# A change to a kernel

A Trainium2 kernel in Tile. Each change is traced through the code before it is run; then its result is given, and at the end why.

## The inputs

From the reference program:

~~~python
D_MODEL = 1024
BATCH = 1
SEQ = 256
DEPTH = 2
CTX_LEN = 256
GRID_W = 64
ROPE_BASE = 10000.0
EPS = 1e-6
HALF = 0.5
N_MOD = 9
D_FF = 2816
A_HEADS = 4
A_DK = 32
A_DV = 64
A_CHUNK = 64
B_HEADS = 6
B_Q_RANK = 256
B_KV_RANK = 128
B_NOPE = 64
B_ROPE = 32
B_DV = 64
B_DQK = B_NOPE + B_ROPE
B_SCALE = B_DQK ** -0.5
DENSE_QBLOCK = 128
C_HEADS = 6
C_KV_HEADS = 2
C_GROUP = C_HEADS // C_KV_HEADS
C_DH = 64
C_SCALE = C_DH ** -0.5
WINDOW = 128
C_BLOCK = 128
IN_SIZES = (A_HEADS * A_DK, A_HEADS * A_DK, A_HEADS * A_DV, A_HEADS * A_DV, 4 * A_HEADS,
            B_Q_RANK, B_KV_RANK, B_ROPE,
            C_HEADS * C_DH, C_KV_HEADS * C_DH, C_KV_HEADS * C_DH)
D_IN = sum(IN_SIZES)
MIX_WIDTH = A_HEADS * A_DV + B_HEADS * B_DV + C_HEADS * C_DH
kernel_name = "hybrid_mlstm_mla_swa_macaron_dit"
_drawn_inputs = setup_inputs
def setup_inputs(seed: int = 0) -> dict:
    key = jax.random.key(seed)
    ks = iter(jax.random.split(key, 32))
    f32 = jnp.float32
    def nrm(shape, fan_in, scale=1.0):
        return jax.random.normal(next(ks), shape, f32) * (scale * fan_in ** -0.5)
    def gain(shape):
        return 1.0 + 0.05 * jax.random.normal(next(ks), shape, f32)
    fbias = jnp.linspace(3.0, 6.0, A_HEADS, dtype=f32)
    zb = jnp.zeros((A_HEADS,), f32)
    gate_base = jnp.concatenate([zb, fbias, zb, fbias])
    return {
        'x': jax.random.normal(next(ks), (BATCH, SEQ, D_MODEL), f32),
        'c': jax.random.normal(next(ks), (BATCH, D_MODEL), f32),
        'ctx': jax.random.normal(next(ks), (BATCH, CTX_LEN, D_MODEL), f32),
        'c_ctx': jax.random.normal(next(ks), (D_MODEL,), f32),
        'ada_w': nrm((DEPTH, D_MODEL, N_MOD * D_MODEL), D_MODEL, 0.5),
        'ada_b': 0.02 * jax.random.normal(next(ks), (DEPTH, N_MOD * D_MODEL), f32),
        'norm_g': gain((DEPTH, 3, D_MODEL)),
        'ffn1_wi': nrm((DEPTH, D_MODEL, 2 * D_FF), D_MODEL),
        'ffn1_wo': nrm((DEPTH, D_FF, D_MODEL), D_FF),
        'ffn2_wi': nrm((DEPTH, D_MODEL, 2 * D_FF), D_MODEL),
        'ffn2_wo': nrm((DEPTH, D_FF, D_MODEL), D_FF),
        'w_in': nrm((DEPTH, D_MODEL, D_IN), D_MODEL),
        'w_out': nrm((DEPTH, MIX_WIDTH, D_MODEL), MIX_WIDTH),
        'mlstm_gate_b': gate_base[None, :] + 0.1 * jax.random.normal(next(ks), (DEPTH, 4 * A_HEADS), f32),
        'mlstm_out_norm': gain((DEPTH, A_HEADS * A_DV)),
        'mla_cq_norm': gain((DEPTH, B_Q_RANK)),
        'mla_ckv_norm': gain((DEPTH, B_KV_RANK)),
        'mla_w_uq': nrm((DEPTH, B_Q_RANK, B_HEADS * B_DQK), B_Q_RANK),
        'mla_w_ukv': nrm((DEPTH, B_KV_RANK, B_HEADS * (B_NOPE + B_DV)), B_KV_RANK),
        'mla_q_norm': gain((DEPTH, B_DQK)),
        'mla_k_norm': gain((DEPTH, B_DQK)),
        'gqa_q_norm': gain((DEPTH, C_DH)),
        'gqa_k_norm': gain((DEPTH, C_DH)),
        'gqa_sink': 0.5 * jax.random.normal(next(ks), (DEPTH, C_HEADS), f32),
    }
def setup_inputs(seed=0):
    import zlib
    import numpy as np
    out = dict(_drawn_inputs(seed))
    spreads = {}
    factors = {'mlstm_out_norm': 8.0,
     'mla_cq_norm': 8.0,
     'mla_ckv_norm': 8.0,
     'mla_q_norm': 8.0,
     'mla_k_norm': 8.0,
     'gqa_q_norm': 8.0,
     'gqa_k_norm': 8.0,
     'gqa_sink': 8.0}
    for name, (base, spread) in spreads.items():
        noise = np.random.default_rng([zlib.crc32(name.encode()), seed]).standard_normal(out[name].shape)
        drawn = base * np.exp(spread * noise) if base else spread * noise
        out[name] = jnp.asarray(drawn.astype(out[name].dtype))
    for name, factor in factors.items():
        out[name] = (out[name] * factor).astype(out[name].dtype)
    return out
~~~

## The kernel

This version passes the check below. Parts that the changes do not touch are left out, as marked.

~~~python
from contextlib import ExitStack
import numpy as np
import concourse.bass as bass
import concourse.bacc as bacc
import concourse.tile as tile
from concourse import mybir
from concourse.bass_utils import run_bass_kernel_spmd
F32 = mybir.dt.float32
F32R = mybir.dt.float32r
AF = mybir.ActivationFunctionType
ALU = mybir.AluOpType
AX = mybir.AxisListType
P = 128
D = 1024
KT = D // P
SEQ = 256
CTX = 256
NT = CTX + SEQ
DEPTH = 2
DFF = 2816
NJ = DFF // P
EPS = 1e-6
GROUPS = [[5, 5], [5, 5], [2]]
WCH = {"k1": 304, "cq": 256, "o": 256, "k2": 256, "v": 256, "q1": 256, "q2": 256}
B_SCALE = 96 ** -0.5
# ... lines 26 to 35 stand in the diff
    def __init__(self, b, l, i, s, h):
        self.b, self.l, self.i, self.s, self.h = b, l, i, s, h
        self.u = slice(s * 256, s * 256 + 256)
        self.sqs = []
    def begin(self):
        p, self.b.phase = self.b.phase, f"norm{self.l}{self.i}{self.s}"
        return p
    def sq(self, kt):
        b, nc, p = self.b, self.b.nc, self.begin()
        t = b.a2([P, 256])
        nc.scalar.activation(t, b.x[kt][:, self.u], AF.Square)
        if kt in (0, *range(NPOOL, KT)):
            self.sqs.append(t)
        else:
            nc.gpsimd.tensor_tensor(self.sqs[0], self.sqs[0], t, op=ALU.add)
        b.phase = p
    def stats(self):
        b, p = self.b, self.begin()
        self.R = b.ps((P, 258), "sc" if self.s else "hold")
        for tt in range(2):
            for t in self.sqs:
                b.mm(self.R[:, 256 + tt:257 + tt], t[:, tt * P:(tt + 1) * P], b.ones, t is self.sqs[0],
                     t is self.sqs[-1])
        self.r = b.sm(2)
        b.rsqrt(self.r, self.R[:, 256:258], 1.0 / D, 2)
        b.phase = p
    def bcast(self):
        b, p = self.b, self.begin()
        for tt in range(2):
            b.mm(self.R[:, tt * P:(tt + 1) * P], self.r[:, tt:tt + 1].to_broadcast([P, P]), b.ident, True, True)
        b.phase = p
# ... lines 67 to 70 left out
        b.phase = p
class Builder:
    def __init__(self, tc, a, es):
# ... lines 74 to 79 left out
        self.raw_p = pool("raw_p", 3)
        self.w4_p = pool("w4_p", 10)
# ... lines 82 to 85 left out
        self.psum = {t: pool("ps_" + t, n, space=bass.MemoryType.PSUM)
                     for t, n in (("sc", 3), ("tr", 2), ("ps", 2), ("hold", 1))}
        self.n = 0
        self.phase = "s"
        self.flip = 0
    def nm(self, s):
        self.n += 1
        return f"{s}_{self.n}"
    def raw(self, shape):
        return self.raw_p.tile(shape, F32, tag="raw", name=self.nm("raw"))
    def w4(self, shape, dt=F32):
        return self.w4_p.tile(shape, dt, tag="w4", name=self.nm("w4"))
    def h2(self, shape, dt=F32):
        return self.h_p.tile(shape, dt, tag="h2", name=self.nm("h2"))
    def big(self, shape, dt=F32):
        return self.big_p.tile(shape, dt, tag="big", name=self.nm("big"))
    def a2(self, shape, dt=F32):
        return self.a2_p.tile(shape, dt, tag="a2", name=self.nm("a2"))
    def lt(self, shape, nm):
        return self.lay_p.tile(shape, F32, tag=nm, name=self.nm(nm))
    def sm(self, n):
        return self.sm_p.tile([P, 32], F32, tag="sm", name=self.nm("sm"))[:, :n]
    def ps(self, shape=(P, 512), tag="ps"):
        return self.psum[tag].tile(list(shape), F32, tag=tag, name=self.nm(tag))
    def lazy(self, f):
# ... lines 111 to 129 stand in the diff
        self.flip ^= 1
        if self.flip:
            self.nc.vector.tensor_copy(out, in_)
        else:
            self.nc.scalar.activation(out, in_, AF.Copy)
    def mm(self, out, lhsT, rhs, start, stop):
        self.nc.tensor.matmul(out, lhsT, rhs, start=start, stop=stop)
    def mm3(self, out, wh, wl, xh, xl, first, last):
        self.mm(out, wh, xh, first, False)
        self.mm(out, wh, xl, False, False)
        self.mm(out, wl, xh, False, last)
    def split(self, raw, alloc, shape, pool=False):
        nc = self.nc
        h = alloc(shape, F32R)
        l = alloc(shape, F32R)
        nc.scalar.activation(h, raw, AF.Copy)
# ... lines 146 to 150 left out
    def setup(self):
        nc, a, c = self.nc, self.a, self.const
        self.cT = c.tile([P, KT, 2], F32, name="cT")
        self.dma(self.cT, a["cT"])
        self.xx = c.tile([P, KT, NT], F32, name="xx")
        self.x = [self.xx[:, kt, :] for kt in range(KT)]
        self.ident = c.tile([P, P], F32, name="ident")
        for s in range(2):
            for k in range(0, KT, 4):
                self.dma(self.xx[:, k:k + 4, s * 256:s * 256 + 256], a["xT"][s, k:k + 4].rearrange("k p t -> p k t"))
            if s == 0:
                self.dma(self.ident, a["ident"])
# ... lines 163 to 172 left out
        self.csil = self.a2([P, KT, 32])
        nc.vector.memset(self.csil, 0.0)
        nc.scalar.activation(self.csil[:, :, 0:2], self.cT, AF.Silu)
# ... lines 176 to 192 left out
    def ada_block(self, blk, w):
        nc = self.nc
        self.phase = "ada_b"
        acc = self.ps((P, 260))
        for hf in range(2):
            for k in range(4):
                nc.tensor.matmul(acc[32 * k:32 * k + 32, 0:256], self.csil[:, 4 * hf + k, :], w[:, 4 * hf + k, :],
                                 start=hf == 0, stop=hf == 1, tile_position=(0, 32 * k))
        ev = self.a2([P, 2, P])
        nc.scalar.activation(ev.rearrange("p a b -> p (a b)"), acc[:, 0:256], AF.Copy)
        for m in range(2):
            self.mm(acc[:, 256 + 2 * m:258 + 2 * m], ev[:, m, :], self.sel, True, True)
        mod = self.mod[0]
        for m in range(2):
            cc = m * KT + blk
            nc.vector.tensor_scalar(mod[:, :, cc], acc[:, 256 + 2 * m:258 + 2 * m], self.ada_b[:, 0, cc:cc + 1], None,
                                    op0=ALU.add)
        nc.vector.tensor_scalar(self.amul[0][:, :, 0, blk], mod[:, :, KT + blk], 1.0, self.norm_g[:, 0, 0, blk:blk + 1],
                                op0=ALU.add, op1=ALU.mult)
    def ada_begin(self):
        self.phase = "ada_c"
        self.cb = {}
        for s in range(2):
            for hf in range(2):
                t = self.cb[s, hf] = self.a2([P, 512])
                self.dma(t, self.a["crow"][s:s + 1, hf * 512:hf * 512 + 512].to_broadcast([P, 512]))
                self.nc.scalar.activation(t, t, AF.Silu)
    def ada_steps(self, l, m):
        nc = self.nc
        st = {}
        def step(kt, hf):
            self.phase = f"ada{l}"
            if kt + hf == 0:
                st["p"] = self.sm(32).rearrange("p (s h k) -> p s h k", s=2, h=2)
            w = self.a2([P, 512])
            self.dma(w, self.a["ada_t"][l * 9 + m - 2, kt, hf])
            for s in range(2):
                nc.vector.tensor_tensor_reduce(out=w if s else self.junk, in0=w, in1=self.cb[s, hf], scale=1.0,
                                               scalar=0.0, op0=ALU.mult, op1=ALU.add,
                                               accum_out=st["p"][:, s, hf, kt:kt + 1])
            if kt < KT - 1 or hf == 0:
# ... lines 234 to 236 left out
            nc.vector.tensor_tensor(p[:, :, 0, :], p[:, :, 0, :], p[:, :, 1, :], op=ALU.add)
            cs = slice(m * KT, (m + 1) * KT)
            for s in range(2):
                dst = self.mod[l][:, s, cs]
                nc.vector.tensor_tensor(dst, p[:, s, 0, :], self.ada_b[:, l, cs], op=ALU.add)
                if kind == 1:
                    nc.vector.scalar_tensor_tensor(self.amul[l][:, s, i, :], dst, 1.0, self.norm_g[:, l, i, :],
                                                   op0=ALU.add, op1=ALU.mult)
                elif kind == 2:
                    nc.vector.tensor_scalar(self.gate[l][:, s, i, :], dst, 1.0 if i == 1 else 0.5, None, op0=ALU.mult)
        return [lambda kt=kt, hf=hf: step(kt, hf) for kt in range(KT) for hf in range(2)]
    def rsqrt(self, out, src, mul, n):
        nc = self.nc
        nc.vector.tensor_scalar(out, src, mul, EPS, op0=ALU.mult, op1=ALU.add)
        nc.gpsimd.tensor_tensor(out, out, self.nhalf[:, :n], op=ALU.pow)
    def modulate(self, l, i, s, kt, R, hh, hl):
        nc = self.nc
        self.phase = f"norm{l}{i}{s}"
        u = slice(s * 256, s * 256 + 256)
        t = self.a2([P, 256])
        sh = self.mod[l][:, s, 3 * i * KT + kt:3 * i * KT + kt + 1]
        nc.vector.scalar_tensor_tensor(t, self.x[kt][:, u], self.amul[l][:, s, i, kt:kt + 1], R,
                                       op0=ALU.mult, op1=ALU.mult)
        if kt % 2 == 0:
            nc.scalar.activation(hh[kt][:, u], t, AF.Identity, bias=sh)
            nc.vector.scalar_tensor_tensor(hl[kt][:, u], t, sh, hh[kt].bitcast(F32)[:, u],
                                           op0=ALU.add, op1=ALU.subtract)
        else:
            nc.scalar.activation(t, t, AF.Identity, bias=sh)
            nc.scalar.activation(hh[kt][:, u], t, AF.Copy)
            nc.gpsimd.tensor_tensor(hl[kt][:, u], t, hh[kt].bitcast(F32)[:, u], op=ALU.subtract)
    def norm_first(self):
        nc = self.nc
        self.phase = "norm000"
        st = [self.ps((P, 1), t) for t in ("tr", "tr", "sc", "sc")]
        R = self.ps(tag="hold")
        Rs = self.a2([P, NT])
        qs = []
        for s in range(2):
            u = slice(s * 256, s * 256 + 256)
            q0, q1 = self.w4([P, 4, 256]), self.w4([P, 4, 256])
            qs.append(q0)
            nc.scalar.activation(q0, self.xx[:, 0:4, u], AF.Square)
            if s == 0:
                nc.vector.tensor_tensor(q1, self.xx[:, 4:8, u], self.xx[:, 4:8, u], op=ALU.mult)
            else:
                nc.scalar.activation(q1, self.xx[:, 4:8, u], AF.Square)
            nc.vector.tensor_tensor(q0, q0, q1, op=ALU.add)
            nc.vector.tensor_tensor(q0[:, 0:2, :], q0[:, 0:2, :], q0[:, 2:4, :], op=ALU.add)
        r = self.sm(4)
        for tt in range(4):
            for k in range(2):
                self.mm(st[tt], qs[tt // 2][:, k, tt % 2 * P:(tt % 2 + 1) * P], self.ones, k == 0, k == 1)
            self.rsqrt(r[:, tt:tt + 1], st[tt], 1.0 / D, 1)
        for tt in range(4):
            self.mm(R[:, tt * P:(tt + 1) * P], r[:, tt:tt + 1].to_broadcast([P, P]), self.ident, True, True)
# ... lines 293 to 295 left out
    def halloc(self, big):
        if big:
            bg = [self.big([P, 6, NT], F32R) for _ in range(3)]
            v = [bg[k // 6][:, k % 6, :] for k in range(16)]
        else:
            v = [self.h2([P, NT], F32R) for _ in range(16)]
        return v[0::2], v[1::2]
    def step(self, g):
        if g is not None:
            p = self.phase
            next(g, None)
            self.phase = p
    def update(self, l, i, d, ps, s):
        xs = self.x[d][:, s * 256:s * 256 + 256]
        self.nc.vector.scalar_tensor_tensor(xs, ps, self.gate[l][:, s, i, d:d + 1], xs, op0=ALU.mult, op1=ALU.add)
    def load_wi(self, l, f, j, pool=False):
        out = []
        for hf in range(2):
            w = self.raw([P, 4, 2, P])
            self.dma(w, self.a["wi"][2 * l + f, j, :, hf * 1024:hf * 1024 + 1024]
                     .rearrange("p (k g c) -> p k g c", k=4, g=2))
            out.append(self.split(w, self.w4, [P, 4, 2, P], pool=pool and hf == 1))
        return out
    def ffn(self, l, i, f, hb, hook=None, final=False, first=False, streams=(0, 1), pre=None, nxt=None):
# ... lines 320 to 323 left out
        tags = ("sc", "tr")
# ... lines 325 to 333 left out
        def act(pg, pu, gh, gl):
            sg = self.a2([P, nt])
            nc.scalar.activation(sg, pg, AF.Silu)
            nc.vector.tensor_tensor(sg, sg, pu, op=ALU.mult)
            nc.scalar.activation(gh, sg, AF.Copy)
            nc.vector.tensor_tensor(gl, sg, gh.bitcast(F32), op=ALU.subtract)
        self.phase = f"ffn{l}{i}"
        if first:
            nj0 = 3
            def wi(kt):
                for j in range(nj0):
# ... lines 345 to 347 left out
                    wts[j].append(self.split(w, self.w4, [P, 4, 2, P], pool=j == 2))
            ada = [self.ada_load(0)]
            Rs = self.norm_first()
            pgs = {j: [self.ps((P, nt), t) for t in tg] for j, tg in enumerate((tags, tags, ("sc", "hold")))}
            wts = {j: [] for j in range(nj0)}
            wi(0)
            ada.append(self.ada_load(1))
# ... lines 355 to 374 left out
        if hook is not None:
# ... lines 376 to 378 left out
        for gi, parts in enumerate(GROUPS):
            gs = []
            for nj in parts:
                if hb:
                    gh, gl = ([self.h2([P, nt], F32R) for _ in range(nj)] for _ in range(2))
                else:
                    gh, gl = (self.big([P, nj, nt], F32R) for _ in range(2))
                    gh, gl = ([t[:, k, :] for k in range(nj)] for t in (gh, gl))
                gs.append((nj, gh, gl))
                for jj in range(nj):
                    if j >= nj0:
                        w = {j: self.load_wi(l, f, j, hook is not None and first)}
# ... lines 391 to 393 left out
                    if hook is not None:
# ... lines 395 to 399 left out
            for d0 in range(0, KT, dn):
                for pi, nj in enumerate(parts):
# ... lines 402 to 407 left out
                if hook is not None:
# ... lines 409 to 412 left out
            if last:
                nx = nxt() if nxt is not None else None
                for s in streams:
                    for d in range(KT):
                        self.down(l, i, d, d % dn, wd, d // dn * dn, gs, (s,), t0)
                        if nx is not None:
# ... lines 419 to 428 left out
                if nx is not None:
# ... lines 430 to 433 left out
    def down(self, l, i, d, dd, wd, d0, gs, streams, t0):
        c0, c1 = streams[0] * 256 - t0, streams[-1] * 256 + 256 - t0
        po = self.ps((P, c1 - c0))
        for pi, (nj, gh, gl) in enumerate(gs):
# ... lines 438 to 443 left out
    def chunk(self, l, name):
        W = WCH[name]
        out = []
        for q in range(0, KT, 1024 // W):
            nk = min(1024 // W, KT - q)
            w = self.raw([P, nk, W])
            self.dma(w, self.a["win_" + name][l, :, q:q + nk, :])
            wh, wl = self.split(w, self.w4, [P, nk, W], pool=q > 0)
            out += [(wh[:, k, :], wl[:, k, :]) for k in range(nk)]
        return out, W
    def proj(self, ch, h, tts):
        (hh, hl), (cw, W) = h, ch
        pss = [self.ps((P, W)) for _ in tts]
        for kt in range(KT):
            wh, wl = cw[kt]
            for tt, ps in zip(tts, pss):
                th, tl = hh[kt][:, tt * P:(tt + 1) * P], hl[kt][:, tt * P:(tt + 1) * P]
                self.mm3(ps, th, tl, wh, wl, kt == 0, kt == KT - 1)
        return pss
    def attend(self, label, s, heads, qT, kT, V, y, masked=False, sink=None):
        nc = self.nc
        nkt = 2 if s == 0 else 4
        nk = nkt * P
        pts = {}
        def tile_(b, h, qi):
            self.phase = label
            tt = 2 * s + qi
            sc = self.ps((P, nk), "sc")
            msk = masked and s == 1
            self.mm(sc, qT(h, tt), kT(h, nk), True, not msk)
# ... lines 474 to 479 stand in the diff
            else:
# ... lines 481 to 490 stand in the diff
            yield
            yield
            self.phase = label
# ... lines 494 to 499 stand in the diff
                self.copy(pts[b][k2][:, :, qi * P:(qi + 1) * P], tr[:, 2 * k2:2 * k2 + 2, :])
            if b == 1 and qi == 1:
                yield
                self.phase = label
                pv = self.ps((P, 256))
                for kt in range(nkt):
# ... lines 506 to 511 stand in the diff
                nc.vector.tensor_tensor(yl[:, u], pv, yh.bitcast(F32)[:, u], op=ALU.subtract)
# ... lines 513 to 523 stand in the diff
        t2 = self.a2([P, n, 2 * half])
        sb = lambda lo, hi: tab[:, g, 1, lo:hi].unsqueeze(1).to_broadcast([P, n, hi - lo])
        nc.vector.tensor_tensor(t2[:, :, :half], X[:, :, half:], sb(0, half), op=ALU.mult)
        nc.vector.tensor_tensor(t2[:, :, half:], X[:, :, :half], sb(half, 2 * half), op=ALU.mult)
        nc.vector.tensor_tensor(X, X, tab[:, g, 0, :].unsqueeze(1).to_broadcast([P, n, 2 * half]), op=ALU.mult)
        nc.vector.tensor_tensor(X, X, t2, op=ALU.add)
    def ropetab(self, base, gains, half, nm):
        nc = self.nc
        tabs = []
        for qi in range(2):
            tab = self.lay_p.tile([P, 2, 2, 2 * half], F32, tag=f"{nm}{qi}", name=self.nm(nm))
            for g in range(2):
                gn = gains[g]
                nc.vector.tensor_tensor(tab[:, g, 0, :], base[:, qi, 0, :], gn, op=ALU.mult)
                nc.vector.tensor_tensor(tab[:, g, 1, :half], base[:, qi, 1, :half], gn[:, half:], op=ALU.mult)
                nc.vector.tensor_tensor(tab[:, g, 1, half:], base[:, qi, 1, half:], gn[:, :half], op=ALU.mult)
            tabs.append(tab)
        return tabs
    def consts(self, l):
        nc, a, lt = self.nc, self.a, self.lt
        self.phase = f"mixpre{l}"
        gcol = self.gcol = lt([P, 16], "gcol")
        self.dma(gcol, a["gcol"][l])
# ... lines 547 to 549 left out
        self.dma(growc, a["grow_c"][l].to_broadcast([P, 2, 64]))
        self.gbias = lt([P, 16], "gbias")
        self.dma(self.gbias, a["gate_b"][l].to_broadcast([P, 16]))
        self.sink = lt([P, 6], "sink")
        self.dma(self.sink, a["sink"][l].to_broadcast([P, 6]))
        gq = self.gq = lt([P, 4], "gq")
        nc.vector.tensor_scalar(gq[:96, 0:2], gcol[:96, 3:5], B_SCALE, None, op0=ALU.mult)
        nc.vector.tensor_scalar(gq[:, 2:3], gcol[:, 7:8], C_SCALE, None, op0=ALU.mult)
        nc.vector.tensor_scalar(gq[:, 3:4], self.ones, C_SCALE, None, op0=ALU.mult)
        self.go = lt([P, 2], "go")
        nc.vector.tensor_scalar(self.go, gcol[:, 9:11], 0.5, None, op0=ALU.mult)
        self.tabs_b = self.ropetab(self.rope_b, (grow[:, 0, :], grow[:, 1, :]), 16, "rtb")
        self.tabs_c = self.ropetab(self.rope_c, (growc[:, 0, :], growc[:, 1, :]), 32, "rtc")
    def load_wu(self, l, c0, n):
        t = self.a2([P, n])
# ... lines 565 to 581 stand in the diff
        self.phase = f"K1_{l}"
        lat = 1 if tt >= 2 else 0
        u = slice(tt * P, (tt + 1) * P)
# ... lines 585 to 605 stand in the diff
        yield
# ... lines 607 to 623 stand in the diff
        lat = 1 if tt >= 2 else 0
        u = slice(tt * P, (tt + 1) * P)
# ... lines 626 to 732 stand in the diff
        nc.scalar.activation(e1, e1, AF.Exp, scale=-1.0)
        yield
# ... lines 735 to 750 stand in the diff
        nc = self.nc
        self.phase = f"mlstm{l}{s}"
        ge, t0 = self.ge, 2 * s
        cu = slice(s * 256, s * 256 + 256)
        mb = self.ps((P, 2, 256), "hold")
        for dr in range(2):
            gi = 32 * dr + hd
            self.mm(mb[:, dr, :], self.ident[:36, gi:gi + 1].to_broadcast([36, P]), self.nat[0][:, cu], True, True)
        wts = [{}, {}]
        hp = slice(32 * hd, 32 * hd + 32)
        for pr in range(s + 1):
            self.phase = f"mlstm{l}{s}"
            sc = self.ps((P, 2, 256), "sc")
            for k in range(2):
# ... lines 765 to 797 stand in the diff
        num = self.ps((P, 2, 2, 65))
        for dr in range(2):
            for t in range(2):
# ... lines 801 to 806 stand in the diff
        nc.vector.tensor_tensor(dv, dv, ds, op=ALU.max)
        nc.vector.tensor_tensor(dv, dv, ge[:, t0:t0 + 2, 1, hd:hd + 33:32].rearrange("p t d -> p d t"), op=ALU.max)
        nc.vector.reciprocal(dv, dv)
        t2 = self.a2([P, 2, 2, 64])
        nc.vector.tensor_tensor(t2, num[:, :, :, 0:64], dv.unsqueeze(3).to_broadcast([P, 2, 2, 64]), op=ALU.mult)
        nc.vector.tensor_tensor(self.hs[s][:, :, hd, :], t2[:, 0], t2[:, 1], op=ALU.add)
    def u_finish(self, l, s):
# ... lines 814 to 825 stand in the diff
            tt = 2 * s + qi
            yv = hs[:, qi, :, :].rearrange("p a b -> p (a b)")
            tr = self.ps((P, 2, P), "tr")
# ... lines 829 to 834 stand in the diff
                                               op0=ALU.mult, op1=ALU.subtract)
    def u_wout(self, l, s, d, nx):
        self.phase = f"wout{l}{s}"
        u = slice(s * 256, s * 256 + 256)
        w = self.raw([P, KT, P])
        self.dma(w, self.a["w_out"][l, d])
        wh, wl = self.split(w, self.w4, [P, KT, P], pool=True)
        yield
        yield
        self.phase = f"wout{l}{s}"
        po = self.ps((P, 256))
        order = (0, 1, 2, 5, 3, 6, 4, 7)
# ... lines 847 to 852 stand in the diff
            if d == 1:
                nx[0].stats()
            if d == 3:
                nx[0].bcast()
                nx[0].mods()
        if s == 1 and d == KT - 1:
            nx[1].stats()
            nx[1].bcast()
            nx[1].mods()
    def mix(self, l, need, pre, nxt):
        nc = self.nc
        streams = (0, 1) if need else (1,)
        qtts = (0, 1, 2, 3) if need else (2, 3)
        self.consts(l)
        ck1 = self.chunk(l, "k1")
        h = pre
        self.phase = f"K1_{l}"
        self.kTB = self.big([96, 6, NT])
# ... lines 871 to 874 left out
        self.qTB = self.big([96, 6, NT])
        bg4 = self.big([P, 3072])
        self.qkTC = bg4[:, 0:2048].rearrange("p (a t) -> p a t", a=4)
        self.oA = bg4[:, 2048:3072].rearrange("p (t c) -> p t c", t=4)
        self.vA = self.lt([P, 4, 4, 65], "vA")
        nc.vector.memset(self.vA[:, :, :, 64:65], 1.0)
        self.gp = self.lt([P, 4, 2, 36], "gp")
        nc.vector.memset(self.gp, 0.0)
        store = {}
        def k1ps(tt):
            if tt % 2 == 0:
                store[tt], store[tt + 1] = self.proj(ck1, h, (tt, tt + 1))
            return store[tt]
        chs = {}
        def chps(name, tt, first):
            if first:
                chs[name] = self.chunk(l, name)
            return self.proj(chs[name], h, (tt,))[0]
        def add(name, f, tts):
            return [((name, tt), f(l, tt, lambda tt=tt: chps(name, tt, tt == tts[0])), set()) for tt in tts]
        tts = (0, 1, 2, 3)
        k1 = [(("k1", tt), self.u_k1(l, tt, lambda tt=tt: k1ps(tt)), set()) for tt in tts]
# ... lines 897 to 903 stand in the diff
        pj += add("q2", lambda l, tt, g: self.u_q(l, tt, g, 1), qtts)
        self.y = [(self.h2([P, NT], F32R), self.h2([P, NT], F32R)) for _ in range(KT)]
        self.hs = {s: self.h2([P, 2, 4, 64]) for s in streams}
        def att(kind, s, hp):
            if kind == "B":
                heads = (2 * hp, 2 * hp + 1)
                t = self.attend(f"attB{l}{s}", s, heads, lambda hd, tt: self.qTB[:, hd, tt * P:(tt + 1) * P],
                                lambda hd, nk: self.kTB[:, hd, 0:nk],
                                lambda kt, hd: self.VB[:, kt, hd * 64:hd * 64 + 64], self.y[2 + hp])
                kn, qn = "k1", "cq"
            else:
                rr = lambda hd: slice(64 * (hd // 3), 64 * (hd // 3) + 64)
                t = self.attend(f"attC{l}{s}", s, (hp, hp + 3), lambda hd, tt: self.qkTC[rr(hd), hd % 3, tt * P:(tt + 1) * P],
                                lambda hd, nk: self.qkTC[rr(hd), 3, 0:nk],
                                lambda kt, hd: self.VC[:, kt, 64 * (hd // 3):64 * (hd // 3) + 64],
                                self.y[5 + hp], masked=True, sink=self.sink)
                kn, qn = "k2", "q1" if hp < 2 else "q2"
            return [((kind, s, hp, k), g, {(kn, tt) for tt in range(2 * s + 2)} | {(qn, 2 * s + k % 2)})
                    for k, g in enumerate(t)]
        early = [t for s in streams for hp in range(2) for t in att("B", s, hp)]
        while pj or early:
            units += pj[:1]
            pj = pj[1:]
            units += early[:1]
            early = early[1:]
        ydep = {}
        for s in streams:
            tiles = [t for u in (("C", 0), ("B", 2), ("C", 1), ("C", 2)) for t in att(u[0], s, u[1])]
            ml = [(("m", s, hd), self.u_mlstm(l, s, hd), {"gates"} | {("v", tt) for tt in range(2 * s + 2)}
                   | {("q2", 2 * s), ("q2", 2 * s + 1)}) for hd in range(4)]
            fin = (("fin", s), self.u_finish(l, s), {("m", s, hd) for hd in range(4)})
            ydep[s] = {("fin", s)} | {(k, s, hp, t) for k in "BC" for hp in range(3) for t in range(4)}
# ... lines 936 to 938 left out
            for k, t in enumerate(tiles):
                units.append(t)
                if k % 3 == 0 and ml:
                    units.append(ml.pop(0))
                    if not ml:
                        fin_at = k + 3
                if not ml and k == fin_at:
                    units.append(fin)
                if k % 3 == 1 and wo:
                    units.append(wo.pop(0))
            units += wo
        units += [(("w", 1, d), self.u_wout(l, 1, d, nx), ydep[1]) for d in range(KT)]
        self.run(units, WIDTH)
# ... lines 952 to 954 left out
    def body(self, dumps=(), upto=99):
# ... lines 956 to 959 left out
        for ph in range(3 * DEPTH):
            l, k = divmod(ph, 3)
            need = l < DEPTH - 1
            box = []
            def nxt(ph=ph, box=box):
                l2, k2 = divmod(ph + 1, 3)
                box.append(self.halloc(k2 == 2))
                return {s: Norm(self, l2, k2, s, box[0]) for s in ((0, 1) if ph < 4 else (1,))}
            if k == 1:
                self.mix(l, need, pre, nxt)
            else:
                q = queues.get(ph)
                def hook(n, q=q):
                    if self.maskn is None:
# ... lines 974 to 980 left out
                self.ffn(l, k, k // 2, k == 2, hook=hook if q else None, final=ph == 5, first=ph == 0, streams=streams,
                         pre=pre, nxt=nxt if ph < 5 else None)
            if f"x{l}{k}" in dumps:
                self.dump(f"x{l}{k}")
            if upto <= ph:
# ... lines 986 to 991 left out
def _layout(inputs):
# ... lines 993 to 997 left out
    o["cT"] = c(np.stack([f["c_ctx"], f["c"][0]], 0).reshape(2, KT, P).transpose(2, 1, 0))
# ... lines 999 to 1005 left out
    for l in range(DEPTH):
        for n in ("ffn1", "ffn2"):
            w = f[n + "_wi"][l].reshape(KT, P, 2, NJ, P)
            wi.append(w.transpose(3, 1, 0, 2, 4).reshape(NJ, P, KT * 2 * P))
            w = f[n + "_wo"][l].reshape(NJ, P, KT, P)
            out, j = [], 0
            for parts in GROUPS:
                js = []
                for nj in parts:
                    js.append((j, nj))
                    j += nj
                dn = dper(parts[0])
                for d in range(0, KT, dn):
                    for j0, nj in js:
                        out.append(w[j0:j0 + nj, :, d:d + dn, :].transpose(1, 0, 2, 3).reshape(-1))
            wo.append(np.concatenate(out))
# ... lines 1022 to 1051 left out
    o["gcol"] = g
# ... lines 1053 to 1055 left out
    o["sink"] = c(f["gqa_sink"][:, None, :])
    o["ident"] = np.eye(P, dtype=np.float32)
# ... lines 1058 to 1090 left out
~~~

## The check

Each version is built for the chip and then run in the instruction-level simulator with its race detector on. The run must end, and the outputs must be finite and agree with the reference within bounds. A version can fail by a data race, a semaphore race, a deadlock, NaN or inf, wrong values, a read of memory that it has not written, or a refusal by the build. The simulator fills memory that was never written with NaN and refuses most reads of bytes that still belong to an earlier tile. Tile gives a tile its slot at its first write; tiles of one tag take their slots in the order in which the code first writes them, while other ready work may be reordered; a deadlock over slots is found when the kernel is built.

## Change 1, to the kernel above

~~~diff
--- before.py
+++ after.py
@@ -26,10 +26,10 @@
 C_SCALE = 64 ** -0.5
 A_SCALE = 32 ** -0.5
 NEG = -1e30
-ADD = 2
+ADD = 1
 NPOOL = 6
 NST = (0, 3, 8)
-WIDTH = 6
+WIDTH = 8
 def dper(nj):
     return {2: 4, 3: 2, 4: 2}.get(nj, 1)
 class Norm:
@@ -111,19 +111,22 @@
         yield from f()
     def run(self, units, width):
         active, units, done = [], list(units), set()
+        def advance(u):
+            r = next(u[1], self)
+            if r is self:
+                active.remove(u)
+                done.add(u[0])
+            elif r is not None:
+                done.add(r)
         while units or active:
             for u in list(active):
-                if next(u[1], self) is self:
-                    active.remove(u)
-                    done.add(u[0])
+                advance(u)
             for _ in range(ADD):
                 u = next((u for u in units if done >= u[2]), None)
                 if u is not None and len(active) < width:
                     units.remove(u)
-                    if next(u[1], self) is self:
-                        done.add(u[0])
-                    else:
-                        active.append(u)
+                    active.append(u)
+                    advance(u)
     def dma(self, out, in_):
         self.nc.sync.dma_start(out=out, in_=in_)
     def copy(self, out, in_):
@@ -474,6 +477,8 @@
             if msk:
                 mk = 3 - qi
                 self.mm(sc[:, mk * P:(mk + 1) * P], self.ident, self.maskn[:, qi, :], False, True)
+            yield
+            self.phase = label
             st = self.sm(4)
             if sink is None:
                 nc.vector.reduce_max(st[:, 0:1], sc, axis=AX.X, negate=True)
@@ -481,10 +486,15 @@
                 sk = sink[:, h:h + 1]
                 nc.vector.reduce_max(st[:, 1:2], sc, axis=AX.X)
                 nc.vector.tensor_scalar(st[:, 0:1], st[:, 1:2], sk, -1.0, op0=ALU.max, op1=ALU.mult)
+            yield
+            self.phase = label
             p = self.a2([P, nk])
             nc.scalar.activation(p, sc, AF.Exp, bias=st[:, 0:1], accum_out=st[:, 2:3])
             if sink is not None:
                 nc.scalar.activation(st[:, 3:4], sk, AF.Exp, bias=st[:, 0:1])
+            yield
+            self.phase = label
+            if sink is not None:
                 nc.vector.tensor_tensor(st[:, 2:3], st[:, 2:3], st[:, 3:4], op=ALU.add)
             nc.vector.reciprocal(st[:, 3:4], st[:, 2:3])
             nc.gpsimd.tensor_scalar(p, p, st[:, 3:4], 1.0, op0=ALU.mult, op1=ALU.mult)
@@ -494,6 +504,8 @@
             tr = self.ps((P, nkt, P), "tr")
             for kt in range(nkt):
                 nc.tensor.transpose(tr[:, kt, :], p[:, kt * P:(kt + 1) * P], self.ident)
+            yield
+            self.phase = label
             if qi == 0:
                 pts[b] = [self.a2([P, 2, 256]) for _ in range(nkt // 2)]
             for k2 in range(nkt // 2):
@@ -506,6 +518,8 @@
                     for b2, h2 in enumerate(heads):
                         nc.tensor.matmul(pv[64 * b2:64 * b2 + 64, :], V(kt, h2), pts[b2][kt // 2][:, kt % 2, :],
                                          start=kt == 0, stop=kt == nkt - 1, tile_position=(0, 64 * b2))
+                yield
+                self.phase = label
                 yh, yl = y
                 u = slice(s * 256, s * 256 + 256)
                 nc.scalar.activation(yh[:, u], pv, AF.Copy)
@@ -513,11 +527,16 @@
         return [tile_(b, h, qi) for b, h in enumerate(heads) for qi in range(2)]
     def qknorm(self, t, nh, dh):
         nc = self.nc
+        ph = self.phase
         sq = self.a2([P, nh, dh])
         nc.scalar.activation(sq, t, AF.Square)
+        yield
+        self.phase = ph
         st = self.sm(nh)
         nc.vector.reduce_sum(st, sq, axis=AX.X)
         self.rsqrt(st, st, 1.0 / dh, nh)
+        yield
+        self.phase = ph
         nc.vector.tensor_tensor(t, t, st.unsqueeze(2).to_broadcast([P, nh, dh]), op=ALU.mult)
     def rope(self, X, n, half, tab, g):
         nc = self.nc
@@ -565,17 +584,29 @@
         self.dma(t, self.a["w_u"][l, :, c0:c0 + n])
         return t
     def headT(self, t, dst, gc, u):
+        ph = self.phase
         for h1 in (0, 3):
+            self.phase = ph
             tr = self.ps((96, 3, P), "tr")
             for b in range(3):
                 self.nc.tensor.transpose(tr[:, b, :], t[:, h1 + b, :], self.ident)
-            self.nc.vector.tensor_scalar(dst[:, h1:h1 + 3, u], tr, gc, None, op0=ALU.mult)
+            yield
+            self.phase = ph
+            if h1:
+                self.nc.scalar.activation(dst[:, h1:h1 + 3, u], tr, AF.Copy, scale=gc)
+            else:
+                self.nc.vector.tensor_scalar(dst[:, h1:h1 + 3, u], tr, gc, None, op0=ALU.mult)
     def lownorm(self, cn, n):
         nc = self.nc
         st = self.sm(1)
         junk = self.a2([P, n])
+        ph = self.phase
         nc.scalar.activation(junk, cn, AF.Square, scale=n ** -0.5, accum_out=st)
+        yield
+        self.phase = ph
         self.rsqrt(st, st, 1.0, 1)
+        yield
+        self.phase = ph
         nc.vector.tensor_scalar(cn, cn, st, None, op0=ALU.mult)
     def u_k1(self, l, tt, getps):
         nc = self.nc
@@ -585,21 +616,25 @@
         if tt == 0:
             self.wukv = [self.load_wu(l, c, 384) for c in (1152, 1536)]
         src = getps()
+        yield
+        self.phase = f"K1_{l}"
         ps = self.a2([P, 304])
         nc.scalar.activation(ps, src, AF.Copy)
         cn, ks = ps[:, 0:P], ps[:, 176:304]
-        self.lownorm(cn, P)
         kk = self.a2([P, 6, 96])
+        yield from self.lownorm(cn, P)
         nc.vector.tensor_copy(kk[:, :, 64:96], ps[:, P:P + 32].unsqueeze(1).to_broadcast([P, 6, 32]))
         for dr in range(2):
             nc.vector.tensor_tensor(self.gp[:, tt, :, 32 * dr:32 * dr + 4],
                                     ps[:, 160 + 8 * dr:168 + 8 * dr].rearrange("p (a b) -> p a b", a=2),
                                     self.gbias[:, 8 * dr:8 * dr + 8].rearrange("p (a b) -> p a b", a=2), op=ALU.add)
-        yield
+        yield "gp", tt
         self.phase = f"K1_{l}"
         tr = self.ps((P, 2, P), "tr")
         nc.tensor.transpose(tr[:, 0, :], cn, self.ident)
         nc.tensor.transpose(tr[:, 1, :], ks, self.ident)
+        yield
+        self.phase = f"K1_{l}"
         cT = self.a2([P, P])
         nc.scalar.activation(cT, tr[:, 0, :], AF.Copy, scale=self.gcol[:, 2:3])
         nc.vector.tensor_copy(self.kTA[:, u], tr[:, 1, :])
@@ -607,17 +642,18 @@
         self.phase = f"K1_{l}"
         pk = self.ps((P, 384), "sc")
         self.mm(pk, cT, self.wukv[0], True, True)
-        nc.scalar.activation(kk[:, :, 0:64], pk.rearrange("p (a b) -> p a b", a=6), AF.Copy)
         pvv = self.ps((P, 384), "sc")
         self.mm(pvv, cT, self.wukv[1], True, True)
+        yield
+        self.phase = f"K1_{l}"
+        nc.scalar.activation(kk[:, :, 0:64], pk.rearrange("p (a b) -> p a b", a=6), AF.Copy)
         self.copy(self.VB[:, tt, :], pvv)
-        self.qknorm(kk, 6, 96)
+        yield from self.qknorm(kk, 6, 96)
         if lat:
             self.rope(kk[:, :, 64:96], 6, 16, self.tabs_b[tt - 2], 1)
         yield
-        yield
         self.phase = f"K1_{l}"
-        self.headT(kk, self.kTB, self.gcol[:96, 5 + lat:6 + lat], u)
+        yield from self.headT(kk, self.kTB, self.gcol[:96, 5 + lat:6 + lat], u)
     def u_cq(self, l, tt, getps, first):
         nc = self.nc
         self.phase = f"cq_{l}"
@@ -626,107 +662,135 @@
         if first:
             self.wuq = [self.load_wu(l, c, 576) for c in (0, 576)]
         src = getps()
+        yield
+        self.phase = f"cq_{l}"
         cn = self.a2([P, 2, P])
         cf = cn.rearrange("p a b -> p (a b)")
         nc.scalar.activation(cf, src, AF.Copy)
-        self.lownorm(cf, 256)
+        yield from self.lownorm(cf, 256)
         yield
         self.phase = f"cq_{l}"
         tr = self.ps((P, 2, P), "tr")
         for b in range(2):
             nc.tensor.transpose(tr[:, b, :], cn[:, b, :], self.ident)
+        yield
+        self.phase = f"cq_{l}"
         cT = self.a2([P, 2, P])
         for b in range(2):
             nc.scalar.activation(cT[:, b, :], tr[:, b, :], AF.Copy, scale=self.gcol[:, b:b + 1])
         yield
         self.phase = f"cq_{l}"
         qq = self.a2([P, 6, 96])
+        pq = [self.ps((P, 288), "sc") for _ in range(2)]
         for hf in range(2):
-            pq = self.ps((P, 288), "sc")
             for b in range(2):
-                self.mm(pq, cT[:, b, :], self.wuq[b][:, hf * 288:hf * 288 + 288], b == 0, b == 1)
-            nc.scalar.activation(qq[:, 3 * hf:3 * hf + 3, :], pq.rearrange("p (a b) -> p a b", a=3), AF.Copy)
-        self.qknorm(qq, 6, 96)
+                self.mm(pq[hf], cT[:, b, :], self.wuq[b][:, hf * 288:hf * 288 + 288], b == 0, b == 1)
+        yield
+        self.phase = f"cq_{l}"
+        for hf in range(2):
+            nc.scalar.activation(qq[:, 3 * hf:3 * hf + 3, :], pq[hf].rearrange("p (a b) -> p a b", a=3), AF.Copy)
+        yield from self.qknorm(qq, 6, 96)
         if lat:
             self.rope(qq[:, :, 64:96], 6, 16, self.tabs_b[tt - 2], 0)
         yield
-        yield
         self.phase = f"cq_{l}"
-        self.headT(qq, self.qTB, self.gq[:96, lat:lat + 1], u)
+        yield from self.headT(qq, self.qTB, self.gq[:96, lat:lat + 1], u)
     def u_o(self, l, tt, getps):
         self.phase = f"o_{l}"
-        self.nc.scalar.activation(self.oA[:, tt, :], getps(), AF.Tanh, scale=0.5)
-        yield
+        ps = getps()
+        yield
+        self.phase = f"o_{l}"
+        self.nc.scalar.activation(self.oA[:, tt, :], ps, AF.Tanh, scale=0.5)
     def u_k2(self, l, tt, getps):
         nc = self.nc
         self.phase = f"K2_{l}"
         lat = 1 if tt >= 2 else 0
         u = slice(tt * P, (tt + 1) * P)
         ps = getps()
+        yield
+        self.phase = f"K2_{l}"
         nc.scalar.activation(self.VC[:, tt, :], ps[:, P:2 * P], AF.Copy)
         qk = self.a2([P, 2, 64])
         nc.scalar.activation(qk, ps[:, 0:P].rearrange("p (a b) -> p a b", a=2), AF.Copy)
-        self.qknorm(qk, 2, 64)
+        yield from self.qknorm(qk, 2, 64)
         if lat:
             self.rope(qk, 2, 32, self.tabs_c[tt - 2], 1)
-        yield
         yield
         self.phase = f"K2_{l}"
         tr = self.ps((P, P), "tr")
         nc.tensor.transpose(tr, qk.rearrange("p a b -> p (a b)"), self.ident)
+        yield
+        self.phase = f"K2_{l}"
         if lat:
             nc.vector.tensor_copy(self.qkTC[:, 3, u], tr)
         else:
             nc.vector.tensor_scalar(self.qkTC[:, 3, u], tr, self.gcol[:, 8:9], None, op0=ALU.mult)
     def u_v(self, l, tt, getps):
         self.phase = f"v_{l}"
-        self.nc.scalar.activation(self.vA[:, tt, :, 0:64], getps().rearrange("p (a b) -> p a b", a=4), AF.Copy)
-        yield
+        ps = getps()
+        yield
+        self.phase = f"v_{l}"
+        self.nc.scalar.activation(self.vA[:, tt, :, 0:64], ps.rearrange("p (a b) -> p a b", a=4), AF.Copy)
     def u_q(self, l, tt, getps, part):
         nc = self.nc
         self.phase = f"q{part}_{l}"
         lat = 1 if tt >= 2 else 0
         u = slice(tt * P, (tt + 1) * P)
         ps = getps()
+        yield
+        self.phase = f"q{part}_{l}"
         n = 4 if part == 0 else 2
         qk = self.a2([P, n, 64])
         nc.scalar.activation(qk, ps[:, 0:64 * n].rearrange("p (a b) -> p a b", a=n), AF.Copy)
         if part == 1:
             qs = self.a2([P, P])
             nc.scalar.activation(qs, ps[:, P:256], AF.Copy, scale=A_SCALE)
-        self.qknorm(qk, n, 64)
+        yield from self.qknorm(qk, n, 64)
         if lat:
             self.rope(qk, n, 32, self.tabs_c[tt - 2], 0)
-        yield
         yield
         self.phase = f"q{part}_{l}"
         tr = self.ps((P, 2, P), "tr")
         for b in range(n // 2):
             nc.tensor.transpose(tr[:, b, :], qk[:, 2 * b:2 * b + 2, :].rearrange("p a b -> p (a b)"), self.ident)
+        if part == 1:
+            nc.tensor.transpose(tr[:, 1, :], qs, self.ident)
+        yield
+        self.phase = f"q{part}_{l}"
         nc.vector.tensor_scalar(self.qkTC[:, 2 * part:2 * part + n // 2, u], tr[:, 0:n // 2, :],
                                 self.gq[:, 2 + lat:3 + lat], None, op0=ALU.mult)
         if part == 1:
-            nc.tensor.transpose(tr[:, 1, :], qs, self.ident)
             nc.scalar.activation(self.qTA[:, u], tr[:, 1, :], AF.Copy)
+    def flip_back(self, dst, src):
+        nc = self.nc
+        nc.vector.tensor_copy(dst[0:32], src[0:32])
+        nc.vector.tensor_copy(dst[32:36, 0:256], src[32:36, 0:256][:, ::-1])
+        nc.vector.tensor_copy(dst[32:36, 256:512], src[32:36, 256:512][:, ::-1])
     def u_gates(self, l):
         nc = self.nc
-        self.phase = f"gates{l}"
         ig, ff, e1 = [self.a2([36, NT]) for _ in range(3)]
-        for k, dst in ((1, ff), (0, ig)):
+        srcs = []
+        for k in (1, 0):
+            self.phase = f"gates{l}"
             src = self.ps((36, NT), "tr")
             for tt in range(4):
                 nc.tensor.transpose(src[:, tt * P:(tt + 1) * P], self.gp[:, tt, k, :], self.ident)
-            nc.vector.tensor_copy(dst[0:32], src[0:32])
-            nc.vector.tensor_copy(dst[32:36, 0:256], src[32:36, 0:256][:, ::-1])
-            nc.vector.tensor_copy(dst[32:36, 256:512], src[32:36, 256:512][:, ::-1])
+            yield
+            self.phase = f"gates{l}"
+            self.flip_back(ff if k else ig, src)
+        yield
+        self.phase = f"gates{l}"
         nc.scalar.activation(e1, ff, AF.Abs)
         nc.scalar.activation(e1, e1, AF.Exp, scale=-1.0)
         nc.scalar.activation(e1, e1, AF.Ln, bias=1.0)
+        yield
         yield
         self.phase = f"gates{l}"
         nc.vector.scalar_tensor_tensor(ff, ff, 0.0, e1, op0=ALU.min, op1=ALU.subtract)
         one36 = self.ones[:36, 0:1].to_broadcast([36, NT])
         nc.vector.tensor_tensor_scan(e1, one36, ff, 0.0, op0=ALU.mult, op1=ALU.add)
+        yield
+        self.phase = f"gates{l}"
         nc.vector.tensor_tensor(ig, ig, e1, op=ALU.subtract)
         nc.vector.tensor_tensor_scan(ff, ig, ig, 0.0, op0=ALU.max, op1=ALU.max)
         nc.vector.tensor_tensor(e1, e1, ff, op=ALU.add)
@@ -735,16 +799,15 @@
         self.phase = f"gates{l}"
         self.nat = [self.a2([36, NT]) for _ in range(3)]
         for dst, src in zip(self.nat, (ff, ig, e1)):
-            nc.vector.tensor_copy(dst[0:32], src[0:32])
-            nc.vector.tensor_copy(dst[32:36, 0:256], src[32:36, 0:256][:, ::-1])
-            nc.vector.tensor_copy(dst[32:36, 256:512], src[32:36, 256:512][:, ::-1])
-        yield
-        yield
-        self.phase = f"gates{l}"
+            self.flip_back(dst, src)
+            yield
+            self.phase = f"gates{l}"
         trg = self.ps((P, 4, 2, 36), "tr")
         for tt in range(4):
             for k in range(2):
                 nc.tensor.transpose(trg[:, tt, k, :], self.nat[1 + k][:, tt * P:(tt + 1) * P], self.ident[:36, :36])
+        yield
+        self.phase = f"gates{l}"
         self.ge = self.lt([P, 4, 2, 36], "ge")
         nc.vector.tensor_copy(self.ge, trg)
     def u_mlstm(self, l, s, hd):
@@ -765,33 +828,34 @@
                 st = 2 * pr + k
                 nc.tensor.matmul(sc[:, k, :], self.kTA[hp, st * P:(st + 1) * P], self.qTA[hp, cu],
                                  start=True, stop=True, tile_position=(32 * hd, 0))
-            for dr in range(2):
+            yield
+            self.phase = f"mlstm{l}{s}"
+            Ws = [self.a2([P, 2, 256]) for _ in range(2)]
+            if pr < s:
+                spans = [[(0, 2), (0, 2)]] * 2
+            else:
+                spans = [[(0, 2), (1, 2)], [(0, 1), (0, 2)]]
+            for dr, W in enumerate(Ws):
                 gi = 32 * dr + hd
-                W = self.a2([P, 2, 256])
-                if pr < s:
-                    spans = [(0, 2), (0, 2)]
-                elif dr == 0:
-                    spans = [(0, 2), (1, 2)]
-                else:
-                    spans = [(0, 1), (0, 2)]
-                for k, (a0, a1) in enumerate(spans):
+                for k, (a0, a1) in enumerate(spans[dr]):
                     st = 2 * pr + k
                     v = slice(a0 * P, a1 * P)
                     nc.scalar.activation(W[:, k, v], mb[:, dr, v], AF.Exp, scale=-1.0, bias=ge[:, st, 0, gi:gi + 1])
-                    if pr == s:
-                        nc.vector.scalar_tensor_tensor(W[:, k, v], W[:, k, v], 1.0, sc[:, k, v],
-                                                       op0=ALU.min, op1=ALU.mult)
                     for t in range(a0, a1):
                         wts[dr][(st, t)] = W[:, k, t * P:(t + 1) * P]
+            yield
+            self.phase = f"mlstm{l}{s}"
+            for dr, W in enumerate(Ws):
                 if pr < s:
                     nc.vector.scalar_tensor_tensor(W, W, 1.0, sc, op0=ALU.min, op1=ALU.mult)
-                else:
-                    sgn = 1 if dr == 0 else -1
-                    for k in range(2):
-                        du = W[:, k, k * P:(k + 1) * P]
-                        nc.gpsimd.affine_select(out=du, in_=du, pattern=[[sgn, P]], compare_op=ALU.is_ge, fill=0.0,
-                                                base=0, channel_multiplier=-sgn)
-            yield
+                    continue
+                sgn = 1 if dr == 0 else -1
+                for k, (a0, a1) in enumerate(spans[dr]):
+                    v = slice(a0 * P, a1 * P)
+                    nc.vector.scalar_tensor_tensor(W[:, k, v], W[:, k, v], 1.0, sc[:, k, v], op0=ALU.min, op1=ALU.mult)
+                    du = W[:, k, k * P:(k + 1) * P]
+                    nc.gpsimd.affine_select(out=du, in_=du, pattern=[[sgn, P]], compare_op=ALU.is_ge, fill=0.0,
+                                            base=0, channel_multiplier=-sgn)
         yield
         yield
         self.phase = f"mlstm{l}{s}"
@@ -801,6 +865,8 @@
                 sts = [k for k in range(4) if (k, t) in wts[dr]]
                 for k in sts:
                     self.mm(num[:, dr, t, :], wts[dr][(k, t)], self.vA[:, k, hd, :], k == sts[0], k == sts[-1])
+        yield
+        self.phase = f"mlstm{l}{s}"
         dv = self.sm(4).rearrange("p (d t) -> p d t", d=2)
         ds = num[:, :, :, 64]
         nc.vector.tensor_scalar(dv, ds, -1.0, None, op0=ALU.mult)
@@ -814,12 +880,10 @@
         nc = self.nc
         self.phase = f"fin{l}{s}"
         hs = self.hs[s]
-        self.qknorm(hs.rearrange("p t h c -> p (t h) c"), 8, 64)
+        yield from self.qknorm(hs.rearrange("p t h c -> p (t h) c"), 8, 64)
         for qi in range(2):
             yv = hs[:, qi, :, :].rearrange("p a b -> p (a b)")
             nc.vector.scalar_tensor_tensor(yv, self.oA[:, 2 * s + qi, :], 1.0, yv, op0=ALU.add, op1=ALU.mult)
-        yield
-        yield
         yield
         self.phase = f"fin{l}{s}"
         for qi in range(2):
@@ -829,6 +893,9 @@
             u = slice(tt * P, (tt + 1) * P)
             for b in range(2):
                 nc.tensor.transpose(tr[:, b, :], yv[:, b * P:(b + 1) * P], self.ident)
+            yield
+            self.phase = f"fin{l}{s}"
+            for b in range(2):
                 yh, yl = self.y[b]
                 nc.scalar.activation(yh[:, u], tr[:, b, :], AF.Copy, scale=self.go[:, b:b + 1])
                 nc.vector.scalar_tensor_tensor(yl[:, u], tr[:, b, :], self.go[:, b:b + 1], yh.bitcast(F32)[:, u],
@@ -847,6 +914,8 @@
         for kt in order:
             yh, yl = self.y[kt]
             self.mm3(po, wh[:, kt, :], wl[:, kt, :], yh[:, u], yl[:, u], kt == order[0], kt == order[-1])
+        yield
+        self.phase = f"wout{l}{s}"
         self.update(l, 1, d, po, s)
         nx[s].sq(d)
         if s == 1 and 0 in nx:
@@ -897,7 +966,7 @@
         k2 = add("k2", self.u_k2, tts)
         units = k1[:2] + k2[:2] + k1[2:] + k2[2:]
         units += add("cq", lambda l, tt, g: self.u_cq(l, tt, g, tt == qtts[0]), qtts)
-        units.append(("gates", self.u_gates(l), set()))
+        units.append(("gates", self.u_gates(l), {("gp", tt) for tt in tts}))
         pj = add("o", self.u_o, qtts)
         pj += add("v", self.u_v, tts)
         pj += add("q1", lambda l, tt, g: self.u_q(l, tt, g, 0), qtts)
~~~

### Trace

1. Hunks in order.
- Constants: `ADD` 2→1, `WIDTH` 6→8.
- `run`: `advance` records a yielded value in `done`.
- `attend`: yields after the score matmul ("sc"), the max, the Exp, the transposes ("tr") and the `pv` matmuls ("ps").
- `qknorm`, `lownorm`, `headT`: now generators; `headT` evacuates its second `tr` on ScalarE with `scale=gc`.
- `u_k1`: yields after `getps()` ("ps"), after the transposes, after `pk`/`pvv` ("sc"); `yield "gp", tt`.
- `u_cq`: both `pq` ("sc") are written before a yield.
- `u_o`, `u_k2`, `u_v`, `u_q`: yield after `getps()` and after the transposes; the `qs` transpose moves up.
- `u_gates`: `flip_back`; yields after each `src` and `trg` ("tr").
- `u_mlstm`: yields with `sc`, `mb` ("hold") and `num` ("ps") live.
- `u_finish`, `u_wout`: yield with `tr` or `po` live.
- `mix`: "gates" depends on `("gp", tt)`.

2. The pools are `("sc", 3), ("tr", 2), ("ps", 2), ("hold", 1)`, eight banks. A yield between write and evacuation lets other units write tiles of the same tag first. Tiles of one tag are first written in code order, so a tile beyond the slot count waits for the release of an older one. A cycle needs the older tile's readers to depend on that waiting tile.

3. `run` by hand, layer 0. Order: k1_0, k1_1, k2_0, k2_1, k1_2, k1_3, k2_2, k2_3, cq0..3, gates. Each round advances the active units oldest first, then adds one unit and runs its first segment.
- Segments of `u_k1`: 0 proj; 1 copy, Square; 2 rsqrt; 3 scale, `gp`; 4 transposes; 5 `cT`; 6 `pk`, `pvv`; 7 evacuation, Square; 8 stats; 9 scale, rope; 10 first `tr`; 11 evacuation, second `tr`; 12 evacuation.
- `u_k2`: 0 proj; 1 copies; 2; 3; 4 `tr`; 5 evacuation.
- A unit added in round a runs segment n in round a+n.
- Adds: k1_0 R1, k1_1 R2, k2_0 R3, k2_1 R4, k1_2 R5, k1_3 R6, k2_2 R7, k2_3 R8 (k2_0 ends in R8), cq0 R9, cq1 R10 (active 8).

4. "ps" in the first rounds. R1 writes A and B (`proj` for tt 0 and 1). R2 copies A. R3 copies B, then k2_0 writes C. R4 copies C, writes D. R5 copies D, then k1_2 writes two. R6 copies one, R7 the other before k2_2 writes. No more than two are live, and each read precedes the reuse in code.

5. "tr" in R5 to R13.
- R5: k1_0 T1. R6: T1 read, k1_1 T2. R7: T2 read, k2_0 T3. R8: T3 read, k2_1 T4. R9: T4 read, k1_2 T5. R10: T5 read, k1_3 T6.
- R11: k1_0 writes T7 (segment 10) with T6 live; k1_3 reads T6; k2_2 writes T8.
- R12: k1_0 reads T7 and writes T9; T8 is still live. k1_1 (segment 10) writes T10, a third tile. T8's reader, k2_2's `tensor_copy(self.qkTC[:, 3, u], tr)`, comes later in the round.
- Does that reader depend on T10? It needs only T8's transpose, which is earlier. Other ready work may be reordered, so the copy can run and free the slot. k2_3's T11 then waits for T9, whose reader (k1_0 segment 12) needs only T9. The overflow delays work and forms no data cycle by itself.

6. Can a second tag close a cycle? Readers of `tr` that first-write a pooled tile matter, among them `cT = self.a2(...)` in `u_k1` and `u_cq`, `ff` and `ig` in `u_gates`, and `pts` in `attend`. They sit in the "a2" write order. An earlier "a2" write that needs a later `tr` would be required. cq0's `cT` in R14 comes before later "a2" writes, and the earlier ones (`sq`, `t2`, `cn`) read "ps"/"sc" results. The depth of `a2_p` is on lines left out.

7. "sc". k1_0 writes 2 in R7 and reads them in R8 before k1_1 writes 2. cq0 segments: `pq` at 6 (R15), read at 7; cq1 writes in R16 after cq0's read. Attention changes this: `sc` is written in segment 0, read by `reduce_max` in 1 and by Exp in 2. With one add per round, a tile added in round a releases in a+2 before the add of that round, so at most two are live from attention alone. Beside `pq` pairs the count can exceed three; the Exp first-writes `p` ("a2").
- Test: a blocked `pq` at segment 6 is evacuated into `qq` one round later, whereas an older score tile has its Exp within two rounds. A younger cq unit... cq units are older than attention units, so in round r+1 `qq` is first-written before that round's `p`. If `pq` (round r) needs a slot held by a score tile written at the end of r−1, its Exp is in round r+1, after `qq`'s first write in "a2" order, and `qq` needs `pq`.

8. Does that timing occur? cq2 and cq3 adds: k2_2 ends R12, so cq2 is added R12; k1_0 and k2_3 end R13, cq3 R13. k1_1 ends R14, gates added R14 (`gp` 3 done in R9). `pq` rounds: R15, R16, R18, R19. Active after R14: k1_2, k1_3, cq0..3, gates: 7. R15 adds o0 (8); R16 o0 ends; next is B tile 0, which needs k1_0, k1_1 and cq0 done. `u_cq` ends at segment 12, cq0 in R21, so o units are added instead. The first score tile comes after the last `pq` write. `pvv` pairs fall in R7, R8, R11, R12, apart from `pq`. This suspicion closes.

9. `u_mlstm` holds `sc` for segments 0 to 2 and, for s=1, `mb` longer. With "hold" at one slot, a second head's `mb` waits for the first head's last Exp into `W`. Its `W` writes ("a2") depend on `mb`. For s=1, head 0 writes `W` in segments 1 and 3. Units run t0, m0, t1, (wo), t2, t3, m1: m1 is added at least four rounds after m0, so m0's segment 3 precedes it in code. This closes.
- "sc" count: in s=1, segment 2 reads `sc` and then writes the next `sc`. m0 added at a: `sc` written a, again at a+2. t1 at a+1 and t2 at a+2 (s=0's `wo` aside). Live at the end of a+2: m0', t1, t2, three. In a+3 t1's Exp runs before t3 writes. When m1 is added, the same pattern repeats. The count stays within 3.

10. "ps": `pv`, `num`, `po` and the projections each live one round, except the second tile of each k1 pair, which lives two. Three in a round is possible. `num`'s reader first-writes `dv` ("sm") and `t2` ("a2"); the others write persistent tiles. The blocked tile's readers come a round later, and older units run first. An older unit writing in round r while younger holders read later in r only delays. Attention `tr` is the same: `pts` is written in round r, and the blocked tile's `pts` in r+1.

11. `pts[1]` and `pts[0]`: tiles are added on successive rounds, so qi=0 creates `pts[b]` before qi=1 reads it. `pv` comes last. `self.ge` and `self.nat` are set before "gates" is done. `gp` is written before each `yield "gp", tt`. `u_finish` reads `oA`, written by o units added far earlier. `scale=gc` is a [96,1] pointer on the partitions of `tr`, which is legal. In `u_q`, part 1 writes `tr[:, 0]` and `tr[:, 1]` before both reads.

12. No data fault and no certain cycle was found. The remaining risk is slot pressure in "a2" with eight units active and long-lived `wukv`, `wuq`, `nat`, `pts`; that depth is not printed. The riskiest access is the third `tr` in R12, closed because its blocker `tensor_copy(self.qkTC[:, 3, u], tr)` needs only T8. A pass is forecast, with deadlock as the alternative.

Verdict before the run: it passes the check (chance of passing: 57 in 100).

### Result

The version deadlocked.

~~~text
DeadlockException: Deadlock detected!
Tile w4_2693_14676 (needed by I-14678, InstActivation from kernel.py::148) is waiting for a slot of tag 'w4' of pool 'w4_p' (bufs=10); all of that tag's slots are held by w4_2671_14535, w4_2672_14536, w4_2674_14541, w4_2675_14542, w4_2678_14572, w4_2679_14573, w4_2683_14606, w4_2684_14607, w4_2688_14641, w4_2689_14642.
Tile raw_2720_14858 (needed by I-14859, InstDMACopy from kernel.py::131) is waiting for a slot of tag 'raw' of pool 'raw_p' (bufs=3); all of that tag's slots are held by raw_2692_14674, raw_2697_14709, raw_2702_14744.
Tile hold_2559_14008 (needed by I-14009, InstMatmult from kernel.py::139) is waiting for a slot of tag 'hold' of pool 'ps_hold' (bufs=1); all of that tag's slots are held by hold_2553_13983.
Tile sc_2571_14054 (needed by I-14055, InstMatmult from kernel.py::829) is waiting for a slot of tag 'sc' of pool 'ps_sc' (bufs=3); all of that tag's slots are held by sc_2560_14011, sc_2564_14028, sc_2567_14037.
If the tiles on a line above must be live at the same time, raise bufs= for their tag or give some of them another tag.
  line 1157, in kernel: nc = build(arrays)
  line 1152, in build: with tile.TileContext(nc) as tc, ExitStack() as es:
~~~

## Trying a fix

Step 9 named this hazard but closed it wrongly. `run` adds the first ready unit, so heads that waited for "q2" can follow in consecutive rounds once the tiles between them are taken. Numbering fits: hold_2553 is one s=1 head's `mb`; hold_2559, sc_2560 and sc_2571 belong to the next.

~~~diff
--- before.py
+++ after.py
@@ -844,5 +844,5 @@
                     for t in range(a0, a1):
                         wts[dr][(st, t)] = W[:, k, t * P:(t + 1) * P]
-            yield
+            yield ("mb", 4 * s + hd) if pr == s else None
             self.phase = f"mlstm{l}{s}"
             for dr, W in enumerate(Ws):
@@ -1000,5 +1000,6 @@
             tiles = [t for u in (("C", 0), ("B", 2), ("C", 1), ("C", 2)) for t in att(u[0], s, u[1])]
             ml = [(("m", s, hd), self.u_mlstm(l, s, hd), {"gates"} | {("v", tt) for tt in range(2 * s + 2)}
-                   | {("q2", 2 * s), ("q2", 2 * s + 1)}) for hd in range(4)]
+                   | {("q2", 2 * s), ("q2", 2 * s + 1)}
+                   | ({("mb", 4 * s + hd - 1)} if 4 * s + hd > 4 * streams[0] else set())) for hd in range(4)]
             fin = (("fin", s), self.u_finish(l, s), {("m", s, hd) for hd in range(4)})
             ydep[s] = {("fin", s)} | {(k, s, hp, t) for k in "BC" for hp in range(3) for t in range(4)}
~~~

Each head now starts only after the previous head's last Exp has been traced, so the release of `mb` never stands behind a younger head's `W` in "a2" order. The chain crosses from s=0 to s=1. With heads three rounds apart, "sc" stays within three. No tile count grows; heads merely start later. The unprinted depth of "a2" and a cycle hidden by the first one remain the risks, and the message shows no "a2" line. Chance of passing: 77 in 100.

The patched version passed the check.

The pass confirms that the chain between heads removes the cycle; it was not run on a chip. The patch cures the fault and gives up overlap between s=1 heads, now at least three rounds apart though two would clear this cycle. Its links between s=0 heads are more than this cycle needs, and no run tested them alone. "heads merely start later" is too broad: an s=0 head's marker comes in the next round, before that round's add.

## Why change 1 failed

The check's rule that tiles of one tag are first written in code order decides the case: a younger head's first `Ws`, which need its own `mb`, preceded the older head's `pr=1` `Ws`, whose Exps free "hold".

In the passing kernel `W` was written in the segment that writes `sc`, so an s=1 head finished reading `mb` one round after entry. Any head entering in a later round came after that in code.

On a chip. The build stops while the instructions are being ordered, so no program exists and nothing reaches a chip.

The trace in hindsight. Step 9 took list order for entry order. `next((u for u in units if done >= u[2]), None)` skips blocked units, and every head waits on `("q2", 2 * s), ("q2", 2 * s + 1)`. The C tiles for `hp < 2` need only "k2" and "q1", so they can overtake.

Step 3 ran only layer 0, and step 8 stopped near R21. With `streams = (1,)`, a hand count, not run, puts heads 0 and 1 in R35 and R36.

Step 9's "The count stays within 3" rests on the same spacing. With heads one round apart, both second score tiles and two attention tiles can be asked for at once, a fourth "sc". Step 12 placed the risk in the depth of "a2", but the write order of that tag decides the case. The "tr" overflow of step 5 is not in the message. Step 10's "the others write persistent tiles" is false for the projections read in `u_k1`, `u_cq`, `u_k2` and `u_q`: their copies first-write "a2" tiles. The message names no "ps" tile.

To carry over. When a change adds yields or alters the add rate of a scheduler that skips unready units, derive each unit's entry round from its dependencies, for every layer. For a tag whose slots can all be held across yields, check that each tile which the holder's remaining readers still need comes, in any shared tag's write order, before the first tile whose write depends on the next holder. Where it must, state that order as a dependency.
